# Start-up reordering: modulation-bias loads on the activation queue, their semaphores, and the first modulation block interleaved with token transposes on the tensor engine

A Trainium2 kernel in raw Bass, reviewed for correctness before it was run.

## The reference

~~~python
import jax, jax.numpy as jnp
from jax import lax
import numpy as np
D_MODEL = 1024
BATCH = 1
SEQ = 256
DEPTH = 1
GRID_W = 64
CTX_LEN = 256
N_MIXERS = 2
N_HEADS = 16
HEAD_DIM = D_MODEL // N_HEADS
NA_MAX_ROWS = 8
NA_COLS = 16
POOL_SIZES = (2, 4, 8, 16)
N_POOL_GROUPS = len(POOL_SIZES)
POOL_GROUP_DIM = D_MODEL // N_POOL_GROUPS
N_EXPERTS = 32
TOP_K = 4
D_EXPERT = D_MODEL
SWIGLU_LIMIT = 7.0
SWIGLU_ALPHA = 1.702
RMS_EPS = 1e-6
N_ATTN_LAYERS = (DEPTH + N_MIXERS - 1) // N_MIXERS
N_POOL_LAYERS = DEPTH // N_MIXERS
kernel_name = 'hybrid_natten_pool_moe_dit'
def rms_norm(x, g):
    xf = x.astype(jnp.float32)
    y = xf * lax.rsqrt(jnp.mean(xf * xf, axis=-1, keepdims=True) + RMS_EPS)
    return (y * g.astype(jnp.float32)).astype(x.dtype)
def adaln(cond, w, b):
    mod = jax.nn.silu(cond) @ w + b
    return jnp.split(mod, 6, axis=-1)
def modulate(x, g, shift, scale):
    return rms_norm(x, g) * (1 + scale) + shift
def neighbourhood_attention(q, k, v, k_ctx, v_ctx, rpb):
    B, L, H, Dh = q.shape
    rows = L // GRID_W
    kh = min(NA_MAX_ROWS, rows)
    kw = NA_COLS
    q = q * (Dh ** -0.5)
    qg = q.reshape(B, rows, GRID_W, H, Dh).transpose(1, 0, 2, 3, 4)
    kg = k.reshape(B, rows, GRID_W, H, Dh)
    vg = v.reshape(B, rows, GRID_W, H, Dh)
    r_idx = jnp.arange(rows)
    row_start = jnp.clip(r_idx - kh // 2, 0, rows - kh)
    c_idx = jnp.arange(GRID_W)
    col_start = jnp.clip(c_idx - kw // 2, 0, GRID_W - kw)
    col_win = col_start[:, None] + jnp.arange(kw)[None, :]
    dc = col_win - c_idx[:, None] + (NA_COLS - 1)
    def row_block(args):
        q_r, r, r0 = args
        k_blk = lax.dynamic_slice_in_dim(kg, r0, kh, axis=1)
        v_blk = lax.dynamic_slice_in_dim(vg, r0, kh, axis=1)
        k_win = k_blk[:, :, col_win]
        v_win = v_blk[:, :, col_win]
        dr = r0 + jnp.arange(kh) - r + (NA_MAX_ROWS - 1)
        bias = rpb[:, dr[:, None, None], dc[None, :, :]]
        s_loc = jnp.einsum('bchd,bicjhd->bhcij', q_r, k_win, preferred_element_type=jnp.float32)
        s_loc = s_loc + bias.transpose(0, 2, 1, 3)[None].astype(jnp.float32)
        s_loc = s_loc.reshape(B, H, GRID_W, kh * kw)
        s_ctx = jnp.einsum('bchd,bnhd->bhcn', q_r, k_ctx, preferred_element_type=jnp.float32)
        p = jax.nn.softmax(jnp.concatenate([s_loc, s_ctx], axis=-1), axis=-1).astype(v.dtype)
        p_loc = p[..., :kh * kw].reshape(B, H, GRID_W, kh, kw)
        p_ctx = p[..., kh * kw:]
        return (jnp.einsum('bhcij,bicjhd->bchd', p_loc, v_win)
                + jnp.einsum('bhcn,bnhd->bchd', p_ctx, v_ctx))
    o = lax.map(row_block, (qg, r_idx, row_start))
    return o.transpose(1, 0, 2, 3, 4).reshape(B, L, H * Dh)
def context_attention(q, k, v):
    B, C, H, Dh = q.shape
    s = jnp.einsum('bqhd,bkhd->bhqk', q * (Dh ** -0.5), k, preferred_element_type=jnp.float32)
    p = jax.nn.softmax(s, axis=-1).astype(v.dtype)
    return jnp.einsum('bhqk,bkhd->bqhd', p, v).reshape(B, C, H * Dh)
def multiscale_pool(h, w, b, scale):
    B, L, D = h.shape
    hf = h.astype(jnp.float32)
    csum = jnp.concatenate([jnp.zeros((B, 1, D), jnp.float32), jnp.cumsum(hf, axis=1)], axis=1)
    t = jnp.arange(L)
    diffs = []
    for g, size in enumerate(POOL_SIZES):
        sl = slice(g * POOL_GROUP_DIM, (g + 1) * POOL_GROUP_DIM)
        lo = jnp.clip(t - size // 2, 0, L)
        hi = jnp.clip(t - size // 2 + size, 0, L)
        cnt = (hi - lo).astype(jnp.float32)[None, :, None]
        mean = (csum[:, hi, sl] - csum[:, lo, sl]) / cnt
        diffs.append(mean - hf[:, :, sl])
    diff = jnp.stack(diffs, axis=2).astype(h.dtype)
    y = jnp.einsum('blgc,gcd->blgd', diff, w) + b
    return y.reshape(B, L, D) * scale
def moe(x, w_router, b_router, w_up, b_up, w_down, b_down):
    B, L, D = x.shape
    xt = x.reshape(B * L, D)
    logits = (xt @ w_router + b_router).astype(jnp.float32)
    top_v, top_i = lax.top_k(logits, TOP_K)
    top_w = jax.nn.softmax(top_v, axis=-1)
    gates = jnp.sum(jax.nn.one_hot(top_i, N_EXPERTS, dtype=jnp.float32) * top_w[..., None], axis=1)
    out = jnp.zeros((B * L, D), jnp.float32)
    for e in range(N_EXPERTS):
        hid = xt @ w_up[e] + b_up[e]
        x_glu = jnp.minimum(hid[:, :D_EXPERT], SWIGLU_LIMIT)
        x_lin = jnp.clip(hid[:, D_EXPERT:], -SWIGLU_LIMIT, SWIGLU_LIMIT)
        act = x_glu * jax.nn.sigmoid(SWIGLU_ALPHA * x_glu) * (x_lin + 1)
        y = act @ w_down[e] + b_down[e]
        out = out + gates[:, e:e + 1] * y.astype(jnp.float32)
    return out.astype(x.dtype).reshape(B, L, D)
def setup_inputs(seed: int = 0) -> dict:
    key = jax.random.key(seed)
    ks = jax.random.split(key, 20)
    f32 = jnp.float32
    D = D_MODEL
    nrm = lambda k, shape, s: jax.random.normal(k, shape, f32) * s
    return {
        'x': nrm(ks[0], (BATCH, SEQ, D), 1.0),
        'c': nrm(ks[1], (BATCH, D), 1.0),
        'ctx': nrm(ks[2], (BATCH, CTX_LEN, D), 1.0),
        'c_ctx': nrm(ks[3], (D,), 1.0),
        'ada_w': nrm(ks[4], (DEPTH, D, 6 * D), 0.5 * D ** -0.5),
        'ada_b': nrm(ks[5], (DEPTH, 6 * D), 0.02),
        'norm_g': 1.0 + nrm(ks[6], (DEPTH, 4, D), 0.05),
        'na_w_qkv': nrm(ks[7], (N_ATTN_LAYERS, D, 3 * D), D ** -0.5),
        'na_w_o': nrm(ks[8], (N_ATTN_LAYERS, D, D), D ** -0.5),
        'na_rpb': nrm(ks[9], (N_ATTN_LAYERS, N_HEADS, 2 * NA_MAX_ROWS - 1, 2 * NA_COLS - 1), 0.1),
        'pool_w': nrm(ks[10], (N_POOL_LAYERS, N_POOL_GROUPS, POOL_GROUP_DIM, POOL_GROUP_DIM), POOL_GROUP_DIM ** -0.5),
        'pool_b': nrm(ks[11], (N_POOL_LAYERS, N_POOL_GROUPS, POOL_GROUP_DIM), 0.02),
        'pool_scale': 1.0 + nrm(ks[12], (N_POOL_LAYERS, D), 0.1),
        'moe_w_router': nrm(ks[13], (DEPTH, D, N_EXPERTS), D ** -0.5),
        'moe_b_router': nrm(ks[14], (DEPTH, N_EXPERTS), 0.01),
        'moe_w_up': nrm(ks[15], (DEPTH, N_EXPERTS, D, 2 * D_EXPERT), D ** -0.5),
        'moe_b_up': nrm(ks[16], (DEPTH, N_EXPERTS, 2 * D_EXPERT), 0.02),
        'moe_w_down': nrm(ks[17], (DEPTH, N_EXPERTS, D_EXPERT, D), D_EXPERT ** -0.5),
        'moe_b_down': nrm(ks[18], (DEPTH, N_EXPERTS, D), 0.02),
    }
def reference(x, c, ctx, c_ctx, ada_w, ada_b, norm_g, na_w_qkv, na_w_o, na_rpb, pool_w, pool_b, pool_scale,
              moe_w_router, moe_b_router, moe_w_up, moe_b_up, moe_w_down, moe_b_down):
    B, L, D = x.shape
    C = ctx.shape[1]
    h_ctx = ctx
    for i in range(DEPTH):
        mixer = i % N_MIXERS
        ctx_needed = any(j % N_MIXERS == 0 for j in range(i + 1, DEPTH))
        sh1, sc1, g1, sh2, sc2, g2 = [m[:, None, :] for m in adaln(c, ada_w[i], ada_b[i])]
        if mixer == 0 or ctx_needed:
            csh1, csc1, cg1, csh2, csc2, cg2 = adaln(c_ctx, ada_w[i], ada_b[i])
            hc = modulate(h_ctx, norm_g[i, 0], csh1, csc1)
        hx = modulate(x, norm_g[i, 0], sh1, sc1)
        if mixer == 0:
            a = i // N_MIXERS
            qkv_x = (hx @ na_w_qkv[a]).reshape(B, L, 3, N_HEADS, HEAD_DIM)
            qkv_c = (hc @ na_w_qkv[a]).reshape(B, C, 3, N_HEADS, HEAD_DIM)
            q, k, v = qkv_x[:, :, 0], qkv_x[:, :, 1], qkv_x[:, :, 2]
            qc, kc, vc = qkv_c[:, :, 0], qkv_c[:, :, 1], qkv_c[:, :, 2]
            mx = neighbourhood_attention(q, k, v, kc, vc, na_rpb[a]) @ na_w_o[a]
            if ctx_needed:
                mc = context_attention(qc, kc, vc) @ na_w_o[a]
        else:
            p = i // N_MIXERS
            mx = multiscale_pool(hx, pool_w[p], pool_b[p], pool_scale[p])
            if ctx_needed:
                mc = multiscale_pool(hc, pool_w[p], pool_b[p], pool_scale[p])
        x = x + g1 * rms_norm(mx, norm_g[i, 1])
        hx2 = modulate(x, norm_g[i, 2], sh2, sc2)
        if ctx_needed:
            h_ctx = h_ctx + cg1 * rms_norm(mc, norm_g[i, 1])
            hc2 = modulate(h_ctx, norm_g[i, 2], csh2, csc2)
            f_all = moe(jnp.concatenate([hx2, hc2], axis=1), moe_w_router[i], moe_b_router[i],
                        moe_w_up[i], moe_b_up[i], moe_w_down[i], moe_b_down[i])
            fx, fc = f_all[:, :L], f_all[:, L:]
            h_ctx = h_ctx + cg2 * rms_norm(fc, norm_g[i, 3])
        else:
            fx = moe(hx2, moe_w_router[i], moe_b_router[i], moe_w_up[i], moe_b_up[i],
                     moe_w_down[i], moe_b_down[i])
        x = x + g2 * rms_norm(fx, norm_g[i, 3])
    return x
_drawn_inputs = setup_inputs
def setup_inputs(seed=0):
    import zlib
    import numpy as np
    out = dict(_drawn_inputs(seed))
    spreads = {}
    factors = {'na_rpb': 4.332, 'moe_b_up': 8.0, 'moe_b_down': 8.0, 'moe_b_router': 2.778}
    for name, (base, spread) in spreads.items():
        noise = np.random.default_rng([zlib.crc32(name.encode()), seed]).standard_normal(out[name].shape)
        drawn = base * np.exp(spread * noise) if base else spread * noise
        out[name] = __import__('jax').numpy.asarray(drawn.astype(out[name].dtype))
    for name, factor in factors.items():
        out[name] = (out[name] * factor).astype(out[name].dtype)
    return out
~~~

## The kernel before

This version passed the check below.

Parts that the change does not touch are left out, as marked.

~~~python
from contextlib import ExitStack
import concourse.bass as bass
import numpy as np
from concourse import mybir
from concourse.alu_op_type import AluOpType as ALU
F32 = mybir.dt.float32
F32R = mybir.dt.float32r
BF16 = mybir.dt.bfloat16
I32 = mybir.dt.int32
ACT = mybir.ActivationFunctionType
AX = mybir.AxisListType
P = 128
D = 1024
TOK = 256
CTX = 256
KC = D // P
HEADS, HD = 16, 64
GRID_W, ROWS, WIN = 64, 4, 16
RPB_ROWS, RPB_COLS = 15, 31
E, TOPK = 32, 4
SLOTS = 64
TWICE = (6, 14, 22)
HALVES = (2, 4, 9, 11, 17, 19, 26, 28)
HALF_SLOTS = SLOTS // 2
SMALL_SHARE = TOK * TOPK * len(HALVES) // (E - 2)
MAX_EXTRA = SMALL_SHARE // (HALF_SLOTS + 1) + (TOK * TOPK - SMALL_SHARE) // (SLOTS + 1) + 1
SECOND = E - 1
FIXED_PLACES = E - 1
PLACE_OF = [p for p in range(FIXED_PLACES) for _ in range(2 if p in TWICE else 1)] + [FIXED_PLACES]
FIXED = len(PLACE_OF) - 1
NCOL = FIXED + 1 + MAX_EXTRA + 1
EPS = 1e-6
NEG = -1.0e30
NOT_A_LOGIT = -3.0e38
LIMIT, ALPHA = 7.0, 1.702
HALF = 512
RING = 12
ADA0, KK, VV, ADA1, ADA2, WO, EXP = 0, 12, 16, 20, 28, 36, 40
QQ = (4, 7, 10, 11)
ADA0_CHUNKS = ((0, 1), (2, 3), (5, 6), (8, 9))
ADA0_FREED = (2, 4, 7, 10)
Q_BANK = 4
PER, UPS = 6, 4
BUFS = 9
BIAS_SLOTS, BIAS_ROWS = 10, 6
SUMS_AT = 5
def build(nc, x, c, ctx_in, c_ctx, ada_w, ada_b, norm_g, w_qkv, w_o, rpb, w_router, b_router,
          w_up, b_up, w_down, b_down, out):
    with ExitStack() as st:
        def sb(name, shape, dt=F32):
            return st.enter_context(nc.sbuf_tensor(name, shape, dt))
        def also(name, shape):
            with nc.sbuf_tensor(name, shape, F32R) as tensor:
                return tensor
        def sem(name):
            return st.enter_context(nc.semaphore(name))
        pair = [st.enter_context(nc.psum_tensor(f"pair{i}", [P, 2, HALF], F32)) for i in range(4)]
# ... lines 58 to 106 left out
        gain_high, gain = late_high[:, 3 * D:4 * D], late[:, 3 * D:4 * D]
        adab = sb("adab", [P, 3, HALF])
        pT_high = also("pT_high", [P, 1024])
        pT_mem = sb("pT_mem", [P, 1024])
        probsT = hT_mem[:, 2048:4096].rearrange("p (u k t) -> p u k t", u=4, k=4)
        wtmp = pT_mem[:, 0:2 * GRID_W].rearrange("p (i c) -> p i c", i=2)
        grow = pT_mem[0:2 * KC, 640:768]
        crow, csig = pT_mem[0:2 * KC, 768:896], pT_mem[0:2 * KC, 896:1024]
        small = pT_mem[:, 0:12 * E].rearrange("p (i e) -> p i e", e=E)
        pick = pT_mem[:, 384:512].rearrange("p (t s) -> p t s", t=2)
# ... lines 117 to 129 left out
        gcol = sb("gcol", [P, 2 * KC])
        ada_rows = sb("ada_rows", [2 * KC, P])
        scol, hcol = sb("scol", [P, 4, 2, 2]), sb("hcol", [P, 4, 2, 2])
        ssq = sb("ssq", [P, 4])
        ssq2 = sb("ssq2", [P, 2, 2])
        ssq3 = sb("ssq3", [P, 2])
        ssq4 = sb("ssq4", [P, 2])
        ms = sb("ms", [P, 8, 2])
        rstd = sb("rstd", [P, 8, 2])
        nmax = sb("nmax", [P, 2, 2])
        psum_p = sb("psum_p", [P, 2, 2])
        rinv = sb("rinv", [P, 2, 2])
        wr = sb("wr", [P, KC, E])
        br = sb("br", [P, E])
        bup = ring[0:E, (ADA2 + 8) % RING, :]
        xe = hT_mem[:, 0:HALF]
        bup_parts = adab[:, 0:2, :].rearrange("p g n -> p (g n)").bitcast(BF16)[0:3 * E, :]
        bup_part = hT_mem[0:E, 2048:3072].bitcast(BF16)
        bdown = extra[0:E, 2048:3072]
        rank_e, gate_e2 = small[:, 6:8, :], small[:, 4:6, :]
        tables = hT_mem[:, 1024:2048]
        rT, count, first = tables[0:E, 0:TOK], tables[0:E, 259:260], tables[0:E, 260:261]
        classes = tables[0:E, 264:266]
        heavy, small_one, my_turn, twice, over, done = (tables[0:E, a:a + 1] for a in range(264, 270))
        middle_turn, heavy_lead, chosen_turn, upto, left, small_lead, at_half = (tables[0:E, a:a + 1] for a in range(272, 279))
        more = tables[0:E, 280:283]
        owner_fixed, owner_over, base_over, base_fixed = (tables[0:E, a:a + NCOL] for a in (704, 768, 832, 896))
        owner, base, place, inside = (tables[0:E, a:a + NCOL] for a in (320, 384, 448, 512))
        owner3 = tables[0:3 * E, 576:576 + NCOL]
        bsel = tables[0:3 * E, 640:640 + SLOTS // 2].bitcast(BF16)
        gate_slot = sb("gate_slot", [P, 1])
        zeros = sb("zeros", [1, P + HALF], BF16)
        rank_col = sb("rank_col", [P, 2, NCOL])
        gate_col = sb("gate_col", [P, 2, NCOL])
        block_no = sb("block_no", [E, NCOL])
        whose_i = sb("whose_i", [1, NCOL], I32)
        total_i = sb("total_i", [1, 1], I32)
        turn = sb("turn", [E, NCOL])
        turn_rank = sb("turn_rank", [E, NCOL])
        middle, last_one, number = sb("middle", [E, 1]), sb("last_one", [E, 1]), sb("number", [E, 1])
        slot_in = [sem(f"slot_in{i}") for i in range(RING)]
        expert_in = [sem(f"expert_in{j}") for j in range(PER)]
        last_in = sem("last_in")
        ring_free = sem("ring_free")
        split_step, x_split, ctx_high, ctx_split = sem("split_step"), sem("x_split"), sem("ctx_high"), sem("ctx_split")
        w_split, split_used = sem("w_split"), sem("split_used")
        in_g0, gcol_ready, cols_ready = sem("in_g0"), sem("gcol_ready"), sem("cols_ready")
        rowsT_done, mod_dve, mod_act = sem("rowsT_done"), sem("mod_dve"), sem("mod_act")
        in_c, in_adab, in_x, in_ctx = sem("in_c"), sem("in_adab"), sem("in_x"), sem("in_ctx")
        in_router, in_gain, in_res = sem("in_router"), sem("in_gain"), sem("in_res")
        in_bdown, in_bup, out_done = sem("in_bdown"), sem("in_bup"), sem("out_done")
        in_bias = [sem(f"in_bias{i}") for i in range(BIAS_SLOTS)]
        pool_step = sem("pool_step")
        consts = sem("consts")
        dve_step = sem("dve_step")
        adab_zero = sem("adab_zero")
        c_sig, c_silu, c_T, cond_ready = sem("c_sig"), sem("c_silu"), sem("c_T"), sem("cond_ready")
        rows_ready, bc_done = sem("rows_ready"), sem("bc_done")
        bc_dve, bc_act = sem("bc_dve"), sem("bc_act")
        ssq_ready, ms_ready, rstd_ready = sem("ssq_ready"), sem("ms_ready"), sem("rstd_ready")
        mod_ready, tr_done, tr_act = sem("mod_ready"), sem("tr_done"), sem("tr_act")
        proj_done, proj_act, proj_dve = sem("proj_done"), sem("proj_act"), sem("proj_dve")
        bias_ready, bias_used = sem("bias_ready"), sem("bias_used")
        s_done, max_ready, exp_ready = sem("s_done"), sem("max_ready"), sem("exp_ready")
        sum_inv, prob_ready, pT_done, pT_ready = sem("sum_inv"), sem("prob_ready"), sem("pT_done"), sem("pT_ready")
        o_done, o_ready = sem("o_done"), sem("o_ready")
        wo_done, x1_ready, h2_ready = sem("wo_done"), sem("x1_ready"), sem("h2_ready")
        in_rows, colsT_done, wr_ready, logit0_done, logit0_ready = sem("in_rows"), sem("colsT_done"), sem("wr_ready"), sem("logit0_done"), sem("logit0_ready")
        x1T_done, x1T_ready, logit_done = sem("x1T_done"), sem("x1T_ready"), sem("logit_done")
        part_logit_done, part_logit_ready = sem("part_logit_done"), sem("part_logit_ready")
        mx_used = sem("mx_used")
        exp_gate_in, exp_gate = sem("exp_gate_in"), sem("exp_gate")
        mask_ready, gates_ready, rank_done = sem("mask_ready"), sem("gates_ready"), sem("rank_done")
        gT_done, gT_ready = sem("gT_done"), sem("gT_ready")
        counts_done, blocks_ready, first_done = sem("counts_done"), sem("blocks_ready"), sem("first_done")
        owner_ready, rT_done, rT_ready, tables_done = sem("owner_ready"), sem("rT_done"), sem("rT_ready"), sem("tables_done")
        tables_ready, rank_ready, bsel_ready, bup_split = sem("tables_ready"), sem("rank_ready"), sem("bsel_ready"), sem("bup_split")
        xe_ready, xeT_done = sem("xe_ready"), sem("xeT_done")
        pick_ready, comb_ready = sem("pick_ready"), sem("comb_ready")
        gather_done, xT_ready, combT_done, combT_ready = sem("gather_done"), sem("xT_ready"), sem("combT_done"), sem("combT_ready")
        glu_done, glu_ready, lin_ready = sem("glu_done"), sem("glu_ready"), sem("lin_ready")
        sig_ready, pre_ready, act_ready = sem("sig_ready"), sem("pre_ready"), sem("act_ready")
        aT_low, aT_high, aT_dve, aT_act = sem("aT_low"), sem("aT_high"), sem("aT_dve"), sem("aT_act")
        y_ready, y_split, slot_gates = sem("y_ready"), sem("y_split"), sem("slot_gates")
        lin_done, y_done = sem("lin_done"), sem("y_done")
        heavy_ready, heavy_counted, over_ready = sem("heavy_ready"), sem("heavy_counted"), sem("over_ready")
        part_done, acc_done = sem("part_done"), sem("acc_done")
        gated, fin_ready = sem("gated"), sem("fin_ready")
        def chunk_here(eng, n):
            twice = any(n % RING in chunks for chunks in ADA0_CHUNKS)
            eng.wait_ge(slot_in[n % RING], 16 * (n // RING + 1 + twice))
        def expert_chunk_here(eng, p, j):
            eng.wait_ge(expert_in[j], p * 16 + 16)
        def slot_of(n):
            return (n + 8) % RING
        def tiles(b):
            rows = HALF_SLOTS if isinstance(b, int) and b < FIXED and PLACE_OF[b] in HALVES else SLOTS
            return P // rows, rows, D * rows // P
        def expert_chunk(p, j):
# ... lines 229 to 273 left out
        LAST_BANKS = ((6, 7), (0, 1))
        carried_rows = pair[3][:, :, :].rearrange("p a n -> p (a n)")
        TR_BANK = [4, 5, 6, 7, 0, 1, 0, 1]
        BC1 = [(0, 0), (0, 1), (0, 2), (0, 3)]
        DUOS = HEADS
        MASK_AT = [5 + i for i in range(HEADS - BIAS_SLOTS)]
        BC_AT = [1, 3, 5, 7]
# ... lines 281 to 283 left out
        def _(sp):
# ... lines 285 to 298 left out
            def load_modulation(x, i):
                n = ADA0_CHUNKS[x][i]
                rows = ada_w[0].rearrange("(i k p) n -> i p k n", p=P, k=4)[i]
                for kind in range(2):
# ... lines 303 to 312 left out
            sp.dma_start(tokens[:, 0:2, :], token_rows(x)).then_inc(in_x, 16)
            for x_ in range(3):
                load_modulation(x_, 0)
                load_modulation(x_, 1)
                load(QQ[x_])
            sp.dma_start(tokens[:, 2:4, :], token_rows(ctx_in)).then_inc(in_ctx, 16)
            load_modulation(3, 0)
# ... lines 320 to 365 left out
            with sp.Fori(FIXED, last_block) as b:
# ... lines 367 to 370 left out
                sp.wait_ge(ring_free, b * PER + (EXP + PER * (FIXED_PLACES - FIXED - 1) + PER))
                for half, landed in enumerate((expert_in[PER - 1], last_in)):
                    n = slice(2 * D * half, 2 * D * half + 2 * D)
                    rows = down_4k[bass.ds(e, 1), 1].rearrange("a p n -> (a p) n")
# ... lines 375 to 424 left out
            pool.wait_ge(pool_step, 8)
            g.tensor_scalar(wtmp[:, 0, :], wmask[:, :], 0.0, NEG, ALU.is_lt, ALU.mult).then_inc(pool_step, 1)
            g.tensor_scalar(wtmp[:, 1, :], wmask[:, :], float(WIN - 1), NEG, ALU.is_gt, ALU.mult).then_inc(pool_step, 1)
            pool.wait_ge(pool_step, 10)
            g.tensor_tensor(wmask[:, :], wtmp[:, 0, :], wtmp[:, 1, :], ALU.add).then_inc(pool_step, 1)
            pool.wait_ge(pool_step, 11)
            powers(1, 2)
            pool.dma_start(wr[:, :, :], w_router[0].rearrange("(k p) e -> p k e", p=P)).then_inc(in_router, 16)
            pool.dma_start(br[:, :], b_router[0:1, :].to_broadcast([P, E])).then_inc(in_router, 16)
            for j in range(4):
                pool.wait_ge(ctx_high, j + 1)
                g.tensor_tensor(hT_low[:, 2 * j:2 * j + 2, TOK:2 * TOK], hT[:, 2 * j:2 * j + 2, TOK:2 * TOK],
                                h_high[j][:, :, TOK:2 * TOK], ALU.subtract).then_inc(ctx_split, 1)
            def gain_row(i):
                if i == 1:
                    pool.wait_ge(split_used, 24)
                else:
                    pool.wait_ge(bc_dve, 2 * i - 2)
                pool.dma_start(gain, norm_g[0][i:i + 1, :].to_broadcast([P, D])).then_inc(in_gain, 16)
            def mask_bias(h):
                s = h % BIAS_SLOTS
                pool.wait_ge(in_bias[s], 32 * (h // BIAS_SLOTS + 1))
                rows8 = bias[:, s, :].rearrange("p (i c) -> p i c", c=GRID_W)
                g.tensor_tensor(rows8, rows8, wmask[:, :].unsqueeze(1).to_broadcast([P, BIAS_ROWS, GRID_W]),
                                ALU.add).then_inc(bias_ready, 1)
            for h in range(BIAS_SLOTS):
                mask_bias(h)
            gain_row(1)
            for m in range(DUOS):
                pool.wait_ge(sum_inv, m + 1)
                for j in range(2):
                    pr = probs[2 * (m % 2) + j]
                    g.tensor_scalar(pr, pr, rinv[:, m % 2, j:j + 1], 1.0, ALU.mult, ALU.mult).then_inc(prob_ready, 1)
                if m in MASK_AT:
                    mask_bias(BIAS_SLOTS + MASK_AT.index(m))
                if m == BC_AT[3] + 1:
                    gain_row(2)
            gain_row(3)
            for k in range(2, 6):
                powers(k, 1)
            powers(6, 1)
            powers(7, 1)
        @block.scalar
        def _(sc):
            s = nc.scalar
            sc.dma_start(crow[0:KC, :], c.rearrange("a (k p) -> (a k) p", p=P)).then_inc(in_c, 16)
            sc.dma_start(crow[KC:2 * KC, :], c_ctx.rearrange("(k p) -> k p", p=P)).then_inc(in_c, 16)
            sc.dma_start(grow[0:KC, :], norm_g[0][0:1, :].rearrange("a (k p) -> (a k) p", p=P)).then_inc(in_g0, 16)
            sc.dma_start(grow[KC:2 * KC, :], norm_g[0][2:3, :].rearrange("a (k p) -> (a k) p", p=P)).then_inc(in_g0, 16)
            sc.wait_ge(adab_zero, 1)
            for r in range(2):
                b0 = ada_b[0][0:2 * D].rearrange("(s x j n) -> s j x n", s=2, x=4, j=2)
                for kind in range(2):
                    at = r + 64 * kind
                    sc.dma_start(adab[at:at + 33:32, 0, :].rearrange("j (x n) -> j x n", x=4), b0[kind]).then_inc(in_adab, 16)
            for r in range(2):
                sc.dma_start(adab[r:r + 97:32, 1:3, :], ada_b[0][2 * D:6 * D].rearrange("(g j n) -> j g n", g=2, j=4)).then_inc(in_adab, 16)
            sc.wait_ge(in_c, 32)
            s.activation(csig, crow, ACT.Sigmoid).then_inc(c_sig, 1)
            sc.wait_ge(c_T, 1)
            sc.wait_ge(cond_ready, 1)
            s.activation(gcol[:, :], bank[1][:, 2 * KC:4 * KC], ACT.Copy).then_inc(gcol_ready, 1)
            s.activation(condT[:, :, 0:2], bank[1][:, 0:2 * KC].rearrange("p (r k) -> p k r", r=2),
                         ACT.Copy).then_inc(cond_ready, 1)
            def squares(t):
                s.activation(kT_mem[:, D * t:D * t + D], tokens[:, t, :], ACT.Square,
                             accum_out=ssq[:, t:t + 1]).then_inc(ssq_ready, 1)
            def take_tokens(i):
                sc.wait_ge(tr_done, i + 1)
                t, k0 = i // 2, 4 * (i % 2)
                s.activation(hT[:, k0:k0 + 4, P * t:P * t + P], bank[TR_BANK[i]][:, :].rearrange("p (k t) -> p k t", k=4),
                             ACT.Copy).then_inc(tr_act, 1)
            def modulate_odd(part, chunks):
                for k in chunks:
                    h = hT[:, k, TOK * part:TOK * part + TOK]
                    s.activation(h, h, ACT.Identity, bias=hcol[:, ada_row(k), ada_group(k), part:part + 1],
                                 scale=scol[:, ada_row(k), ada_group(k), part:part + 1]).then_inc(mod_act, 1)
            sc.wait_ge(in_x, 16)
            squares(0)
            squares(1)
            for i in range(4):
                take_tokens(i)
            sc.wait_ge(tr_act, 4)
            sc.wait_ge(cols_ready, 4)
            modulate_odd(0, (1,))
            sc.wait_ge(cols_ready, 8)
            modulate_odd(0, (3,))
            sc.wait_ge(in_ctx, 16)
            squares(2)
            squares(3)
            for x_ in range(2, 4):
                sc.wait_ge(cols_ready, 4 * x_ + 4)
                modulate_odd(0, (2 * x_ + 1,))
            for i in range(4, 8):
                take_tokens(i)
            sc.wait_ge(tr_act, 8)
            modulate_odd(1, range(1, KC, 2))
            for b in range(0, KC // 2, 2):
                sc.wait_ge(proj_done, b + 1)
                s.activation(two_rows(b), backwards(q_bank(b)), ACT.Copy, scale=HD ** -0.5).then_inc(proj_act, 1)
            for i in range(8, 24, 2):
                proj_here(sc, i)
                if i < 16:
                    s.activation(kT[:, i - 8, :], bank[i % 8][:, :], ACT.Copy).then_inc(proj_act, 1)
                else:
                    s.activation(v[:, (i - 16) // 2, 0:HALF], bank[i % 8][:, :], ACT.Copy).then_inc(proj_act, 1)
            def take_shift2(i):
                sc.wait_ge(bc_done, 2 + i + 1)
                s.activation(shift2[:, HALF * i:HALF * i + HALF], bank[7][:, :], ACT.Copy).then_inc(bc_act, 1)
            def softmax_exp(m):
                sc.wait_ge(max_ready, m + 1)
                if m >= 2:
                    sc.wait_ge(pT_done, m - 1)
                for j in range(2):
# ... lines 539 to 547 left out
            def turn_rows(g, first_row):
                sc.wait_ge(rows_ready, g + 4)
                for j in range(2):
                    row = first_row + 32 * j
                    k = KC * (g - 1) + 4 * j
                    sc.dma_start(ada_rows[k:k + 4, :], adab[row:row + 1, g, :].rearrange("a (m p) -> a m p", p=P)).then_inc(in_rows, 16)
            for m in range(DUOS):
                softmax_exp(m)
# ... lines 556 to 612 left out
            def block_step(b, is_first=False):
# ... lines 614 to 618 left out
                sc.wait_ge(glu_ready, b + 1)
                s.activation(sig, glu, ACT.Sigmoid, scale=ALPHA).then_inc(sig_ready, 1)
                take_xe(b + 1)
                sc.wait_ge(aT_high, b + 1)
# ... lines 623 to 643 left out
        def _(ve):
            d = nc.vector
            steps = [0]
            def step(ins):
                ins.then_inc(dve_step, 1)
                steps[0] += 1
                ve.wait_ge(dve_step, steps[0])
            d.memset(adab[:, :, :], 0.0).then_inc(adab_zero, 1)
            d.memset(condT[:, :, :], 0.0).then_inc(cond_ready, 1)
            ve.wait_ge(c_sig, 1)
            d.tensor_tensor(csig, csig, crow, ALU.mult).then_inc(c_silu, 1)
            ve.wait_ge(pool_step, 2)
            ve.wait_ge(consts, 9)
            d.tensor_scalar(sel[:, 0, :], ones[:, :], 1.0, pmod[:, 0:1], ALU.subtract, ALU.is_equal)
            step(d.tensor_scalar(sel[:, 1, :], ones[:, :], pmod[:, 0:1], None, ALU.is_equal))
            def make_turns():
                d.memset(turn[:, FIXED + 1:NCOL], -1.0)
                d.memset(turn_rank[:, :], 0.0)
                middles = [p for p in range(2, E) if p not in TWICE and p not in HALVES]
                turns = {0: 0, 1: 1} | {p: 2 + i for i, p in enumerate(list(TWICE) + middles + list(HALVES))}
                b = 0
                while b <= FIXED:
                    end = b + 1
                    if PLACE_OF[b] in TWICE:
                        end = b + 2
                        d.memset(turn[:, b:end], float(turns[PLACE_OF[b]]))
                    else:
                        while end <= FIXED and turns[PLACE_OF[end]] - end == turns[PLACE_OF[b]] - b:
                            end += 1
                        d.tensor_scalar(turn[:, b:end], block_no[:, b:end], float(turns[PLACE_OF[b]] - b), None, ALU.add)
                    b = end
                d.tensor_scalar(number[:, :], pmod[0:E, :], 1.0, None, ALU.add)
                d.tensor_scalar(last_one[:, :], pmod[0:E, :], float(SECOND), None, ALU.is_equal)
                step(d.tensor_scalar(middle[:, :], pmod[0:E, :], float(SECOND), None, ALU.is_lt))
                for p in TWICE:
                    b = PLACE_OF.index(p) + 1
                    d.memset(turn_rank[:, b:b + 1], -float(SLOTS))
                step(d.scalar_tensor_tensor(middle[:, :], pmod[0:E, :], 0.0, middle[:, :], ALU.is_gt, ALU.mult))
            make_turns()
            def mean_squares(k, src, cols):
                d.tensor_scalar(ms[:, k, 0:cols], src, 1.0 / D, EPS, ALU.mult, ALU.add).then_inc(ms_ready, 1)
            def norm_tokens(part):
                ve.wait_ge(ssq_ready, 2 * part + 2)
                mean_squares(part, ssq[:, 2 * part:2 * part + 2], 2)
                ve.wait_ge(rstd_ready, part + 1)
                for t in range(2 * part, 2 * part + 2):
                    d.tensor_scalar(tokens[:, t, :], tokens[:, t, :], rstd[:, part, t % 2:t % 2 + 1], None,
                                    ALU.mult).then_inc(mod_ready, 1)
            def take_rows(g):
                ve.wait_ge(ring_free, (ADA1, ADA2)[g - 1] + KC)
                ve.wait_ge(rowsT_done if g == 1 else bc_done, 4)
                rows = adab[:, g, :]
                d.tensor_tensor(rows, bank[7][:, :], rows, ALU.add).then_inc(rows_ready, 1)
            def take_columns(x_):
                n = slice(P * x_, P * x_ + P)
                ve.wait_ge(ring_free, ADA0_FREED[x_])
                ve.wait_ge(in_adab, 96)
                d.tensor_tensor(adab[:, 0, n], bank[x_ % 2][:, n], adab[:, 0, n], ALU.add).then_inc(rows_ready, 1)
                if x_ == 0:
                    ve.wait_ge(gcol_ready, 1)
                ve.wait_ge(rowsT_done, x_ + 1)
                cols = bank[2 + x_ % 2][:, n].rearrange("p (j s) -> p j s", j=4)
                gains = gcol[:, 2 * x_:2 * x_ + 2]
                for part in range(2):
                    d.scalar_tensor_tensor(scol[:, x_, :, part], cols[:, 2:4, part], 1.0, gains, ALU.add, ALU.mult).then_inc(cols_ready, 1)
                    d.tensor_copy(hcol[:, x_, :, part], cols[:, 0:2, part]).then_inc(cols_ready, 1)
                ve.wait_ge(cols_ready, 4 * x_ + 4)
            def modulate_even(part, chunks):
                for k in chunks:
                    h = hT[:, k, TOK * part:TOK * part + TOK]
                    d.tensor_scalar(h, h, scol[:, ada_row(k), ada_group(k), part:part + 1],
                                    hcol[:, ada_row(k), ada_group(k), part:part + 1], ALU.mult, ALU.add).then_inc(mod_dve, 1)
            def split_x(j):
                ve.wait_ge(mod_dve, j + 1)
                ve.wait_ge(mod_act, j + 1)
                h = hT[:, 2 * j:2 * j + 2, 0:TOK]
                step(d.tensor_copy(h_high[j][:, :, 0:TOK], h))
                d.tensor_tensor(hT_low[:, 2 * j:2 * j + 2, 0:TOK], h, h_high[j][:, :, 0:TOK], ALU.subtract).then_inc(x_split, 1)
            def high_ctx(j):
                ve.wait_ge(mod_dve, 4 + j + 1)
                ve.wait_ge(mod_act, 4 + j + 1)
                d.tensor_copy(h_high[j][:, :, TOK:2 * TOK], hT[:, 2 * j:2 * j + 2, TOK:2 * TOK]).then_inc(ctx_high, 1)
            def split_weights(s):
                if s % 2 == 0:
                    chunk_here(ve, step_chunk(s))
                if s >= 2:
                    ve.wait_ge(split_used, s - 1)
                slot, cols = step_columns(s)
                w = ring[:, slot, cols]
                step(d.tensor_copy(w_high[s % 2], w))
                d.tensor_tensor(ring_low[:, slot, cols], w, w_high[s % 2], ALU.subtract).then_inc(w_split, 1)
            def take_queries():
                for b in range(1, KC // 2, 2):
                    ve.wait_ge(proj_done, b + 1)
                    d.tensor_scalar(two_rows(b), backwards(q_bank(b)), HD ** -0.5, None, ALU.mult).then_inc(proj_dve, 1)
            def take_projections(what):
                for i in range(8 * what + 1, 8 * what + 8, 2):
                    proj_here(ve, i)
                    if what == 1:
                        d.tensor_copy(kT[:, i - 8, :], bank[i % 8][:, :]).then_inc(proj_dve, 1)
                    else:
                        d.tensor_copy(v[:, (i - 16) // 2, HALF:D], bank[i % 8][:, :]).then_inc(proj_dve, 1)
            def modulate_block(x_):
                modulate_even(0, (2 * x_,))
                split_x(x_)
            norm_tokens(0)
            take_columns(0)
# ... lines 751 to 1006 left out
                    ve.wait_ge(acc_done, last_block * 4 + 2)
                rows = carried_rows if t == 0 else acc[:, t, :]
                d.tensor_tensor(tmp[:, t, :], rows, gate2[:, :], ALU.mult).then_inc(gated, 1)
            def last_mean(t):
                ve.wait_ge(ssq_ready, 11 + t)
                mean_squares(6 + t, ssq4[:, t:t + 1], 1)
            def finish(t):
                ve.wait_ge(gated, t + 1)
                ve.wait_ge(rstd_ready, 7 + t)
                for i in range(2):
                    h = slice(HALF * i, HALF * i + HALF)
                    d.scalar_tensor_tensor(tmp[:, t, h], tmp[:, t, h], rstd[:, 6 + t, 0:1], x1[:, t, h],
                                           ALU.mult, ALU.add).then_inc(fin_ready, 1)
            add_part(1, last_block, banks=LAST_BANKS[1])
            last_mean(0)
            gate_rows(0)
            last_mean(1)
            finish(0)
            gate_rows(1)
            finish(1)
        @block.tensor
        def _(pe):
            mm, tr = nc.tensor.matmul, nc.tensor.transpose
            def idle_products(dst, count):
                for _ in range(count):
                    mm(dst[:, 0:P], ident[:, :], ident[:, :], start=True, stop=True)
            pe.wait_ge(consts, 9)
            idle_products(bank[3], 10)
            pe.wait_ge(c_silu, 1)
            pe.wait_ge(in_g0, 32)
            tr(bank[1][:, 2 * KC:4 * KC], grow, ident[0:2 * KC, 0:2 * KC])
            tr(bank[1][:, 0:2 * KC], csig, ident[0:2 * KC, 0:2 * KC]).then_inc(c_T, 1)
            pe.wait_ge(cond_ready, 2)
            def transpose_tokens(i):
                t, k0 = i // 2, 4 * (i % 2)
                pe.wait_ge(mod_ready, t + 1)
                if i >= 6:
                    pe.wait_ge(tr_act, i - 1)
                for j in range(4):
                    last = tr(bank[TR_BANK[i]][:, P * j:P * j + P], tokens[:, t, P * (k0 + j):P * (k0 + j) + P], ident[:, :])
                last.then_inc(tr_done, 1)
            def ada(g, b):
                for k in range(KC):
                    n = (ADA1, ADA2)[g - 1] + k
                    chunk_here(pe, n)
                    for j in range(4):
                        last = mm(bank[b][32 * j:32 * j + 32, :], condT[:, k, :], wchunk(n)[:, HALF * j:HALF * j + HALF],
                                  start=k == 0, stop=k == KC - 1)
                    last.then_inc(ring_free, 1)
            def ada_block(x_):
                for i, n in enumerate(ADA0_CHUNKS[x_]):
                    chunk_here(pe, n)
                    for k in range(4 * i, 4 * i + 4):
                        for j in range(4):
                            c0 = D * (j // 2) + TOK * (k % 4) + P * (j % 2)
                            last = mm(bank[x_ % 2][32 * j:32 * j + 32, P * x_:P * x_ + P], condT[:, k, :],
                                      wchunk(n)[:, c0:c0 + P], start=k == 0, stop=k == KC - 1)
                    last.then_inc(ring_free, 1)
            def turn_columns(x_):
                pe.wait_ge(rows_ready, x_ + 1)
                n = slice(P * x_, P * x_ + P)
                tr(bank[2 + x_ % 2][:, n], adab[:, 0, n], ident[:, :]).then_inc(rowsT_done, 1)
            def broadcast(g, jobs, banks):
                for (r, j), b in zip(jobs, banks):
                    mm(bank[b][:, :], sel[32 * j:32 * j + 32, r, :], adab[32 * j:32 * j + 32, g, :],
                       start=True, stop=True).then_inc(bc_done, 1)
            ada_block(0)
            idle_products(bank[3], 6)
            turn_columns(0)
            for i in range(4):
                transpose_tokens(i)
            idle_products(bank[3], 8)
            def parts_of(s):
                k = s % KC
                pe.wait_ge(w_split, s + 1)
                if s < KC:
                    pe.wait_ge(x_split, k // 2 + 1)
                elif s < 2 * KC:
                    pe.wait_ge(ctx_split, k // 2 + 1)
                slot, cols = step_columns(s)
                w_parts = ring_low[:, slot, cols], w_high[s % 2], w_high[s % 2]
                h_parts = h_high[k // 2][:, k % 2, :], h_high[k // 2][:, k % 2, :], hT_low[:, k, :]
                return list(enumerate(zip(w_parts, h_parts)))
            def query_step(k, tiles=range(KC)):
                parts = parts_of(k)
                if k == 0:
                    pe.wait_ge(tr_act, 4)
                    for b in range(KC // 2):
                        mm(q_bank(b), zeros[:, 0:P], zeros[:, P:P + HALF], start=True, stop=False)
                for i in tiles:
                    for part, (w, h) in parts:
                        last = mm(q_bank(i // 2)[:, TOK * (i % 2):TOK * (i % 2) + TOK], w[:, P * i:P * i + P], h[:, 0:TOK],
                                  start=False, stop=False)
                        if part == 0 and i == KC - 1 and k % 2 == 1:
                            last.then_inc(ring_free, 1)
                    if i == KC - 1:
                        last.then_inc(split_used, 1)
                    if k == KC - 1 and i % 2 == 1:
                        mm(q_bank(i // 2), zeros[:, 0:P], zeros[:, P:P + HALF], start=False, stop=True).then_inc(proj_done, 1)
            query_step(0)
            ada_block(1)
            query_step(1, (0, 1))
            turn_columns(1)
            query_step(1, range(2, KC))
            query_step(2)
            ada_block(2)
            query_step(3, (0, 1))
            turn_columns(2)
            query_step(3, range(2, KC))
            query_step(4)
            ada_block(3)
            query_step(5, (0, 1))
            turn_columns(3)
            query_step(5, range(2, KC))
            for i in range(4, 8):
                transpose_tokens(i)
            query_step(6)
            query_step(7)
            for s in range(KC, 3 * KC):
                what, k = s // KC, s % KC
                parts = parts_of(s)
# ... lines 1128 to 1224 left out
            for t in range(2):
                if t == 1:
                    idle_products(bank[4], 2)
                pe.wait_ge(x1_ready, t + 1)
                if t == 1:
# ... lines 1230 to 1236 left out
                if t == 1:
                    idle_products(bank[4], 2)
                for half in range(2):
                    pe.wait_ge(x1T_ready, 2 * t + half + 1)
# ... lines 1241 to 1250 left out
            mm(bank[0][:, E:2 * E], ones[:, :], mask[:, 0, :], start=True, stop=False)
            idle_products(bank[4], 6)
            pe.wait_ge(mask_ready, 2)
            mm(bank[0][:, E:2 * E], before[:, :], mask[:, 1, :], start=False, stop=True).then_inc(rank_done, 1)
            idle_products(bank[4], 3)
            pe.wait_ge(h2_ready, 2)
            def gather(b, frees=False):
# ... lines 1258 to 1448 left out
_INS = ["x", "c", "ctx", "c_ctx", "ada_w", "ada_b", "norm_g", "na_w_qkv", "na_w_o", "na_rpb", "moe_w_router",
        "moe_b_router", "moe_w_up", "moe_b_up", "moe_w_down", "moe_b_down"]
def kernel(**inputs):
# ... lines 1452 to 1455 left out
    for name in _INS:
        a = np.ascontiguousarray(inputs[name])
        arrays[f"in_{name}"] = a
        args.append(nc.dram_tensor(f"in_{name}", a.shape, mybir.dt.from_np(a.dtype), kind="ExternalInput").ap())
    args.append(nc.dram_tensor("out_x", (1, TOK, D), F32, kind="ExternalOutput").ap())
# ... lines 1461 to 1464 left out
~~~

## The change

The change shortens the start of the kernel. The sigmoid of the conditioning is issued before the modulation-bias loads. The bias rows for the later modulation groups are loaded after the conditioning is ready, under their own semaphore `in_adab_rest`, so the first columns wait only for the group they use. On the tensor engine, the first modulation block is split into its two weight chunks, and the token transposes fill the time until the second chunk arrives and the bias has been added.

~~~diff
--- before.py
+++ after.py
@@ -175,8 +175,9 @@
         w_split, split_used = sem("w_split"), sem("split_used")
         in_g0, gcol_ready, cols_ready = sem("in_g0"), sem("gcol_ready"), sem("cols_ready")
         rowsT_done, mod_dve, mod_act = sem("rowsT_done"), sem("mod_dve"), sem("mod_act")
         in_c, in_adab, in_x, in_ctx = sem("in_c"), sem("in_adab"), sem("in_x"), sem("in_ctx")
+        in_adab_rest = sem("in_adab_rest")
         in_router, in_gain, in_res = sem("in_router"), sem("in_gain"), sem("in_res")
         in_bdown, in_bup, out_done = sem("in_bdown"), sem("in_bup"), sem("out_done")
         in_bias = [sem(f"in_bias{i}") for i in range(BIAS_SLOTS)]
         pool_step = sem("pool_step")
@@ -470,23 +471,23 @@
             sc.dma_start(crow[0:KC, :], c.rearrange("a (k p) -> (a k) p", p=P)).then_inc(in_c, 16)
             sc.dma_start(crow[KC:2 * KC, :], c_ctx.rearrange("(k p) -> k p", p=P)).then_inc(in_c, 16)
             sc.dma_start(grow[0:KC, :], norm_g[0][0:1, :].rearrange("a (k p) -> (a k) p", p=P)).then_inc(in_g0, 16)
             sc.dma_start(grow[KC:2 * KC, :], norm_g[0][2:3, :].rearrange("a (k p) -> (a k) p", p=P)).then_inc(in_g0, 16)
+            sc.wait_ge(in_c, 32)
+            s.activation(csig, crow, ACT.Sigmoid).then_inc(c_sig, 1)
             sc.wait_ge(adab_zero, 1)
             for r in range(2):
                 b0 = ada_b[0][0:2 * D].rearrange("(s x j n) -> s j x n", s=2, x=4, j=2)
                 for kind in range(2):
                     at = r + 64 * kind
                     sc.dma_start(adab[at:at + 33:32, 0, :].rearrange("j (x n) -> j x n", x=4), b0[kind]).then_inc(in_adab, 16)
-            for r in range(2):
-                sc.dma_start(adab[r:r + 97:32, 1:3, :], ada_b[0][2 * D:6 * D].rearrange("(g j n) -> j g n", g=2, j=4)).then_inc(in_adab, 16)
-            sc.wait_ge(in_c, 32)
-            s.activation(csig, crow, ACT.Sigmoid).then_inc(c_sig, 1)
             sc.wait_ge(c_T, 1)
             sc.wait_ge(cond_ready, 1)
             s.activation(gcol[:, :], bank[1][:, 2 * KC:4 * KC], ACT.Copy).then_inc(gcol_ready, 1)
             s.activation(condT[:, :, 0:2], bank[1][:, 0:2 * KC].rearrange("p (r k) -> p k r", r=2),
                          ACT.Copy).then_inc(cond_ready, 1)
+            for r in range(2):
+                sc.dma_start(adab[r:r + 97:32, 1:3, :], ada_b[0][2 * D:6 * D].rearrange("(g j n) -> j g n", g=2, j=4)).then_inc(in_adab_rest, 16)
             def squares(t):
                 s.activation(kT_mem[:, D * t:D * t + D], tokens[:, t, :], ACT.Square,
                              accum_out=ssq[:, t:t + 1]).then_inc(ssq_ready, 1)
             def take_tokens(i):
@@ -691,14 +692,15 @@
                                     ALU.mult).then_inc(mod_ready, 1)
             def take_rows(g):
                 ve.wait_ge(ring_free, (ADA1, ADA2)[g - 1] + KC)
                 ve.wait_ge(rowsT_done if g == 1 else bc_done, 4)
+                ve.wait_ge(in_adab_rest, 32)
                 rows = adab[:, g, :]
                 d.tensor_tensor(rows, bank[7][:, :], rows, ALU.add).then_inc(rows_ready, 1)
             def take_columns(x_):
                 n = slice(P * x_, P * x_ + P)
                 ve.wait_ge(ring_free, ADA0_FREED[x_])
-                ve.wait_ge(in_adab, 96)
+                ve.wait_ge(in_adab, 64)
                 d.tensor_tensor(adab[:, 0, n], bank[x_ % 2][:, n], adab[:, 0, n], ALU.add).then_inc(rows_ready, 1)
                 if x_ == 0:
                     ve.wait_ge(gcol_ready, 1)
                 ve.wait_ge(rowsT_done, x_ + 1)
@@ -1052,10 +1054,11 @@
                     for j in range(4):
                         last = mm(bank[b][32 * j:32 * j + 32, :], condT[:, k, :], wchunk(n)[:, HALF * j:HALF * j + HALF],
                                   start=k == 0, stop=k == KC - 1)
                     last.then_inc(ring_free, 1)
-            def ada_block(x_):
-                for i, n in enumerate(ADA0_CHUNKS[x_]):
+            def ada_block(x_, halves=range(2)):
+                for i in halves:
+                    n = ADA0_CHUNKS[x_][i]
                     chunk_here(pe, n)
                     for k in range(4 * i, 4 * i + 4):
                         for j in range(4):
                             c0 = D * (j // 2) + TOK * (k % 4) + P * (j % 2)
@@ -1069,14 +1072,16 @@
             def broadcast(g, jobs, banks):
                 for (r, j), b in zip(jobs, banks):
                     mm(bank[b][:, :], sel[32 * j:32 * j + 32, r, :], adab[32 * j:32 * j + 32, g, :],
                        start=True, stop=True).then_inc(bc_done, 1)
-            ada_block(0)
-            idle_products(bank[3], 6)
+            ada_block(0, (0,))
+            for i in range(2):
+                transpose_tokens(i)
+            ada_block(0, (1,))
+            for i in range(2, 4):
+                transpose_tokens(i)
             turn_columns(0)
-            for i in range(4):
-                transpose_tokens(i)
-            idle_products(bank[3], 8)
+            idle_products(bank[3], 10)
             def parts_of(s):
                 k = s % KC
                 pe.wait_ge(w_split, s + 1)
                 if s < KC:
~~~

## The check

The check is the build for the chip, then a run in the instruction-level simulator with its race detector on. The run must end, and the outputs must be finite and agree with the reference within bounds. The ways it can end:

A. it passes
B. a data race: two accesses to the same memory (SBUF, PSUM or DRAM) that nothing orders, a PSUM bank conflict among them
C. a semaphore race: a wait that different increments can meet, or an increment or clear that is not ordered with a wait and can change what the wait sees
D. deadlock or hang: instructions wait on each other for ever, whether the build finds the cycle, the simulator stops, or the run times out
E. NaN or inf turns up in an output or on the way
F. wrong values: finite, but they differ from the reference by more than the check allows
G. a read of memory that was never written or still holds another tile's data, or an access out of bounds
H. the build refuses the kernel: no space, an operand or instruction that the hardware rules do not allow, or a check of the builder such as low-precision accumulation
I. the chip stops the program with an error

## The review, before the run

**Deadlock from the new tensor order (the main risk).** PE now runs `ada_block(0, (0,))`, transposes 0 and 1, `ada_block(0, (1,))`, transposes 2 and 3, then `turn_columns(0)`.
- Transposes 0 and 1 wait for `mod_ready` 1, and 2 and 3 wait for 2.
- Both increments come from `norm_tokens(0)`, which DVE runs before `take_columns(0)`.
- `norm_tokens(0)` needs `ssq_ready` 2 and `rstd_ready` 1. The squares need `in_x`, and SP issues that load ahead of the visible `load_modulation` calls. They also follow the condT copy on the scalar engine, which waits for `c_T` and `cond_ready` 1, both raised before any `ada_block`.
- `rstd_ready` comes from `powers` on the pool queue. The call for index 0 is not shown, and nothing shown ties it to `ring_free`.
- `take_columns(0)` then waits for `ring_free` 2, raised by the second half, and for `rowsT_done` 1, raised after transposes that need only `mod_ready` 2. DVE has already given both. No cycle.

**PSUM accumulation across the split.** `ada_block(0)` accumulates in `bank[0][..., 0:128]`, with `start` only at k=0.
- The transposes in between go to `TR_BANK` 4 and 5, so no start flag clears bank 0's written bits.
- `halves` gives k = 0..3 from chunk 0 and 4..7 from chunk 1, as before. The default `range(2)` leaves blocks 1 to 3 unchanged.

**Bank conflicts.**
- ACT reads banks 4 to 7 in `take_tokens(i)` only after `tr_done` i+1. Meanwhile PE writes a later transpose bank, bank 0, bank 2 or bank 3.
- DVE reads bank 0 after `ring_free` 2. PE's next write there is `ada_block(2)`, which follows `turn_columns(1)` and its wait for `rows_ready` 2.
- `idle_products(bank[3], 10)` runs while DVE may read bank 2, which is a different bank. Bank 3's first useful data is written later, by `turn_columns(1)` at columns 128:256.
- Banks 4 to 7 are reused by `query_step(0)` only after `tr_act` 4.

**Counts on the bias semaphores.**
- Group 0: 2 values of r × 2 kinds × 16 = 64, matching `ve.wait_ge(in_adab, 64)`.
- Groups 1 and 2: 2 × 16 = 32, matching `ve.wait_ge(in_adab_rest, 32)`.
- Each wait asks for the full total, so no partial set of DMA completions can satisfy it.

**Data order on `adab`.**
- Both sets of loads follow `sc.wait_ge(adab_zero, 1)` on the same queue, so the memset cannot overwrite them.
- `take_columns` touches only `adab[:, 0, n]`. The late loads write `1:3`, so in-flight data is disjoint.
- `take_rows` is the first shown reader of groups 1 and 2, and it has the new wait. PE broadcasts and `turn_rows` follow through `rows_ready`. The later `bup_parts` alias reuses groups 0 and 1 long after that.

**Earlier sigmoid.** `csig` waits for `in_c` 32, the total of its two loads. DVE's multiply waits for `c_sig`. `crow`, `csig`, `grow` and the pool's `wtmp` are disjoint columns of `pT_mem`, so losing the earlier `adab_zero` wait exposes nothing.

**Lost transitive order.** The transposes used to follow `rows_ready` 1, and now they do not.
- They read `tokens` under `mod_ready` and write fresh banks.
- ACT's `hT` writes are the first shown use of that memory.
- DVE's `modulate_even(0, ...)` needed its own order after `take_tokens` in the old version too, because `turn_columns(0)` then preceded the transposes.

**Other checks.** `ring_free` still rises to 1 and 2 at the same chunks, so the SP waits and `ADA0_FREED` hold. `tr_done` order is unchanged. One semaphore brings the listed total to about 147. The arithmetic is unchanged, so the numerics are too.

**Least trust:** the hidden pool prefix before `powers` for index 0. PE now needs its result between the two halves of the first block, so a dependency there on the second half would hang.

Chances: A 93%, B 2%, C 1%, D 2%, E 0.3%, F 0.7%, G 0.4%, H 0.5%, I 0.1%.
Forecast: A

## The result

The version passed the check. It also gave the right result on a Trainium2 chip.

## An earlier try

An earlier version of this change failed with a semaphore race:

~~~text
SemaphoreRace: DVE (I-2282) waits for semaphore $133 in_adab >= 64, which can be met by Activation (I-1940) (incremented it to 16), Activation (I-1941) (incremented it to 32), Activation (I-1942) (incremented it to 48), Activation (I-1943) (incremented it to 64) and also by Activation (I-1942) (incremented it to 48), Activation (I-1943) (incremented it to 64), Activation (I-1948) (incremented it to 80), Activation (I-1949) (incremented it to 96): on hardware the wait may pass after either.
~~~

From that version to this one:

~~~diff
--- before.py
+++ after.py
@@ -170,18 +170,19 @@
         slot_in = [sem(f"slot_in{i}") for i in range(RING)]
         expert_in = [sem(f"expert_in{j}") for j in range(PER)]
         last_in = sem("last_in")
         ring_free = sem("ring_free")
         split_step, x_split, ctx_high, ctx_split = sem("split_step"), sem("x_split"), sem("ctx_high"), sem("ctx_split")
         w_split, split_used = sem("w_split"), sem("split_used")
         in_g0, gcol_ready, cols_ready = sem("in_g0"), sem("gcol_ready"), sem("cols_ready")
         rowsT_done, mod_dve, mod_act = sem("rowsT_done"), sem("mod_dve"), sem("mod_act")
         in_c, in_adab, in_x, in_ctx = sem("in_c"), sem("in_adab"), sem("in_x"), sem("in_ctx")
+        in_adab_rest = sem("in_adab_rest")
         in_router, in_gain, in_res = sem("in_router"), sem("in_gain"), sem("in_res")
         in_bdown, in_bup, out_done = sem("in_bdown"), sem("in_bup"), sem("out_done")
         in_bias = [sem(f"in_bias{i}") for i in range(BIAS_SLOTS)]
         pool_step = sem("pool_step")
         consts = sem("consts")
         dve_step = sem("dve_step")
         adab_zero = sem("adab_zero")
         c_sig, c_silu, c_T, cond_ready = sem("c_sig"), sem("c_silu"), sem("c_T"), sem("cond_ready")
         rows_ready, bc_done = sem("rows_ready"), sem("bc_done")
@@ -479,19 +480,19 @@
                 for kind in range(2):
                     at = r + 64 * kind
                     sc.dma_start(adab[at:at + 33:32, 0, :].rearrange("j (x n) -> j x n", x=4), b0[kind]).then_inc(in_adab, 16)
             sc.wait_ge(c_T, 1)
             sc.wait_ge(cond_ready, 1)
             s.activation(gcol[:, :], bank[1][:, 2 * KC:4 * KC], ACT.Copy).then_inc(gcol_ready, 1)
             s.activation(condT[:, :, 0:2], bank[1][:, 0:2 * KC].rearrange("p (r k) -> p k r", r=2),
                          ACT.Copy).then_inc(cond_ready, 1)
             for r in range(2):
-                sc.dma_start(adab[r:r + 97:32, 1:3, :], ada_b[0][2 * D:6 * D].rearrange("(g j n) -> j g n", g=2, j=4)).then_inc(in_adab, 16)
+                sc.dma_start(adab[r:r + 97:32, 1:3, :], ada_b[0][2 * D:6 * D].rearrange("(g j n) -> j g n", g=2, j=4)).then_inc(in_adab_rest, 16)
             def squares(t):
                 s.activation(kT_mem[:, D * t:D * t + D], tokens[:, t, :], ACT.Square,
                              accum_out=ssq[:, t:t + 1]).then_inc(ssq_ready, 1)
             def take_tokens(i):
                 sc.wait_ge(tr_done, i + 1)
                 t, k0 = i // 2, 4 * (i % 2)
                 s.activation(hT[:, k0:k0 + 4, P * t:P * t + P], bank[TR_BANK[i]][:, :].rearrange("p (k t) -> p k t", k=4),
                              ACT.Copy).then_inc(tr_act, 1)
             def modulate_odd(part, chunks):
@@ -686,19 +687,19 @@
                 ve.wait_ge(ssq_ready, 2 * part + 2)
                 mean_squares(part, ssq[:, 2 * part:2 * part + 2], 2)
                 ve.wait_ge(rstd_ready, part + 1)
                 for t in range(2 * part, 2 * part + 2):
                     d.tensor_scalar(tokens[:, t, :], tokens[:, t, :], rstd[:, part, t % 2:t % 2 + 1], None,
                                     ALU.mult).then_inc(mod_ready, 1)
             def take_rows(g):
                 ve.wait_ge(ring_free, (ADA1, ADA2)[g - 1] + KC)
                 ve.wait_ge(rowsT_done if g == 1 else bc_done, 4)
-                ve.wait_ge(in_adab, 96)
+                ve.wait_ge(in_adab_rest, 32)
                 rows = adab[:, g, :]
                 d.tensor_tensor(rows, bank[7][:, :], rows, ALU.add).then_inc(rows_ready, 1)
             def take_columns(x_):
                 n = slice(P * x_, P * x_ + P)
                 ve.wait_ge(ring_free, ADA0_FREED[x_])
                 ve.wait_ge(in_adab, 64)
                 d.tensor_tensor(adab[:, 0, n], bank[x_ % 2][:, n], adab[:, 0, n], ALU.add).then_inc(rows_ready, 1)
                 if x_ == 0:
                     ve.wait_ge(gcol_ready, 1)
~~~

## Which parts matter

Each of these was run through the same check:

- the change without its part at lines 474 to 474 (from `sc.wait_ge(adab_zero, 1)`) of the kernel before: deadlocked ("DeadlockException: Deadlock detected! / simulate(): machine quiescent with 7 timeline(s) still parked — deadlock: /   core 0 I-1800: parked on SemWait { wait: SyncWait { sync_type: semaphore, id: 166, ant_name: Some("ms_ready"), wait_mode: sem_ge_imm, wait_value: Some(1), wait_reg: None }, receive_overhead_ns: 35 }")
- the change without its part at lines 480 to 489 (from `for r in range(2):`) of the kernel before: failed with a data race ("RaceCondition: Single-core race (core 0) / WRITE(pT_mem) without proper synchronization with prior op READ(pT_mem) which is PE instruction #12, but this WRITE is only synchronized with PE instructions through #0. / Prior Instruction I-3016 :  PE Matmult out=[dt.float32@pair0_set+512:[[1024, 128], [1, 16]]] in=[dt.float32@ident_set:[[128, 16], [1, 16]], dt.float32@pT_mem_set+896:[[1024, 16], [1, 128]]] start_tensor_calc=True stop_tensor_calc=True is_transpose=True tile_size=(32, 128) tile_position=(0, 0)  update:S[c_T]++1")
- the change without its part at lines 700 to 700 (from `ve.wait_ge(in_adab, 96)`) of the kernel before: deadlocked ("DeadlockException: Deadlock detected! / simulate(): machine quiescent with 56 timeline(s) still parked — deadlock: /   core 0 I-1822: parked on SemWait { wait: SyncWait { sync_type: semaphore, id: 166, ant_name: Some("ms_ready"), wait_mode: sem_ge_imm, wait_value: Some(2), wait_reg: None }, receive_overhead_ns: 35 }")

## Why

**The split of the bias semaphore decides, and an earlier try shows it.** Group 0 of `adab` is loaded by four DMAs (2 values of `r` × 2 of `kind`), which raise `in_adab` to 64. Groups 1 and 2 are loaded by two DMAs, which raise `in_adab_rest` to 32.
- `take_columns` waits `ve.wait_ge(in_adab, 64)` and `take_rows` waits `ve.wait_ge(in_adab_rest, 32)`. Each is the full total of its semaphore, so only one set of loads can meet it.
- In the earlier try all six loads raised `in_adab`, and the same wait for 64 failed as a SemaphoreRace. The tool listed a second set that meets it: I-1942, I-1943, I-1948 and I-1949, without I-1940 and I-1941. DVE could then have added `adab[:, 0, n]` while two of its own bias loads were still in flight.
- Issue order on one queue does not help. The Trainium skill, page "DMA: Bandwidth & Descriptors", says that completion is not FIFO per issuing engine and that in-flight DMAs sharing a semaphore can fill each other's counts.

**The lowered wait belongs to the split.** With the old wait for 96 left in `take_columns`, the run deadlocked. In DVE's code `norm_tokens(0)` comes first and raises `ms_ready` to 1. `take_columns(0)` follows and waits for 96 on a semaphore that ends at 64. The second `ms_ready` increment is in `mean_squares` for part 1, which DVE never reaches. The printed instruction, parked on `ms_ready` 2, waits for DVE.

**The sigmoid must be issued exactly once.**
- Without the inserted pair, the sigmoid is gone, since the other part of the change removes the old one. DVE's `ve.wait_ge(c_sig, 1)` stands before `norm_tokens(0)`, so `ms_ready` never reaches 1. The run deadlocked with a waiter on `ms_ready` 1.
- With lines 480 to 489 left as they were, a second sigmoid writes `csig`, and nothing makes it wait for DVE's multiply or PE's transpose, which the first sigmoid has set going. That run also left all six loads on `in_adab`, but the report is about the second write. The tool reported a write to `pT_mem` against a PE read at `pT_mem_set+896`, 16 rows of 128 columns. That is `tr(bank[1][:, 0:2 * KC], csig, ...)`. PE instruction #12 fits 10 idle products plus two transposes, counted from one.
- In the passing version, the chain `in_c` 32, sigmoid, `c_sig`, multiply, `c_silu`, transpose has a single write at each step.

**The tensor order holds by the code.**
- Transposes 0 and 1 need `mod_ready` 1, and 2 and 3 need 2. DVE gives both in `norm_tokens(0)`, before `take_columns(0)` waits for `ring_free` 2. Scalar's squares need `in_x` and the earlier condT copy, which depends on nothing from `ada_block(0)`.
- The split block accumulates in columns 0:128 of bank 0 with `start=k == 0`. The transposes between the halves write banks 4 and 5, so no start flag clears bank 0's written bits.
- DVE's read of bank 0 is closed by `rows_ready` 1, which PE awaits in `turn_columns(0)`, long before bank 0 is written again.

**Late bias loads.** They follow `sc.wait_ge(adab_zero, 1)` on the same engine, so the memset cannot overwrite them. They write `adab[..., 1:3, :]`, while `take_columns` uses only group 0.

**Not settled.**
- Dropping the wait on `in_adab_rest` from `take_rows` alone: not run. By the code, it would leave nothing shown between the late loads and the add.
- The tensor reorder without the other parts, or with the turn of the columns put elsewhere: not run.
- The body of `powers` is left out, so its freedom from a cycle rests on the pass, not on a shown line.
- No timing is shown, so the evidence does not say whether the start became shorter.

## On a chip

This version also gave the right result on a Trainium2 chip, so the pass was borne out there; how many runs were made is not shown. What a single good result leaves open is other DMA completion orders, which the code covers for these bias loads by giving each group of loads its own semaphore and waiting for its total. That DMA completion may vary rests on the skill's DMA page and on the earlier try's message, which says the wait may pass after either set on hardware.

## The review in hindsight

The forecast A was right. The deciding step was "Each wait asks for the full total, so no partial set of DMA completions can satisfy it". That is the very rule the earlier try broke, with six loads on one semaphore and a wait for 64. The count of 64 and 32 in the review matches the loops.

The tensor-order argument also held: `norm_tokens(0)` precedes `take_columns(0)` on DVE, and the squares do not depend on the first block. The place given the least trust, the hidden pool prefix before `powers` for index 0, was a fair choice, because no shown line closes it, and the pass did so.

One argument took a longer way than needed. For bank 0 the review relied on `turn_columns(1)` and `rows_ready` 2, though `turn_columns(0)` already waits for `rows_ready` 1, which is the increment of that very read. The conclusion is the same.

## What to carry to other kernels

When a wait is lowered so that it covers only some of the DMAs on a semaphore, list every DMA that can raise that semaphore before the wait passes. If another set can reach the count, give that set its own semaphore and wait for each total, because issue order does not order completion. When loads move to a new semaphore, change every wait on the old total in the same step, since one left behind deadlocks. When an instruction is moved, check that it is issued exactly once: here leaving it out deadlocked and issuing it twice raced with a reader.
